# A change to a kernel

A Trainium2 kernel in Tile. Each change is traced through the code before it is run; then its result is given, and at the end why.

## The inputs

From the reference program:

~~~python
D_MODEL = 1024
BATCH = 1
SEQ = 256
DEPTH = 2
GRID_W = 64
CTX_LEN = 256
D_FF = 2816
CONV_WIDTH = 31
CONV_PAD = (CONV_WIDTH - 1) // 2
N_Q_HEADS = 16
N_KV_HEADS = 4
HEAD_DIM = 64
WINDOW = 128
BLOCK = 128
ROPE_BASE = 10000.0
NORM_EPS = 1e-6
N_MOD = 9
N_CONV_LAYERS = (DEPTH + 1) // 2
N_ATTN_LAYERS = DEPTH // 2
Q_DIM = N_Q_HEADS * HEAD_DIM
KV_DIM = N_KV_HEADS * HEAD_DIM
kernel_name = "hybrid_conv_swa_macaron_prefix_trunk"
_drawn_inputs = setup_inputs
def setup_inputs(seed: int = 0) -> dict:
    key = jax.random.key(seed)
    ks = jax.random.split(key, 32)
    f32 = jnp.float32
    def nrm(k, shape, s):
        return jax.random.normal(k, shape, f32) * s
    D, F = D_MODEL, D_FF
    NC, NA = N_CONV_LAYERS, N_ATTN_LAYERS
    return {
        "x": nrm(ks[0], (BATCH, SEQ, D), 1.0),
        "c": nrm(ks[1], (BATCH, D), 1.0),
        "ctx": nrm(ks[2], (BATCH, CTX_LEN, D), 1.0),
        "c_ctx": nrm(ks[3], (D,), 1.0),
        "norm_g": 1.0 + nrm(ks[4], (DEPTH, 3, D), 0.05),
        "ada_w": nrm(ks[5], (DEPTH, D, N_MOD * D), D ** -0.5),
        "ada_b": nrm(ks[6], (DEPTH, N_MOD * D), 0.02),
        "ffn1_wi": nrm(ks[7], (DEPTH, D, 2 * F), D ** -0.5),
        "ffn1_wo": nrm(ks[8], (DEPTH, F, D), F ** -0.5),
        "ffn2_wi": nrm(ks[9], (DEPTH, D, 2 * F), D ** -0.5),
        "ffn2_wo": nrm(ks[10], (DEPTH, F, D), F ** -0.5),
        "conv_pw1_w": nrm(ks[11], (NC, D, 2 * D), D ** -0.5),
        "conv_pw1_b": nrm(ks[12], (NC, 2 * D), 0.02),
        "conv_dw_w": nrm(ks[13], (NC, CONV_WIDTH, D), CONV_WIDTH ** -0.5),
        "conv_dw_b": nrm(ks[14], (NC, D), 0.02),
        "conv_ln_g": 1.0 + nrm(ks[15], (NC, D), 0.05),
        "conv_ln_b": nrm(ks[16], (NC, D), 0.02),
        "conv_pw2_w": nrm(ks[17], (NC, D, D), D ** -0.5),
        "conv_pw2_b": nrm(ks[18], (NC, D), 0.02),
        "attn_w_qkv": nrm(ks[19], (NA, D, Q_DIM + 2 * KV_DIM), D ** -0.5),
        "attn_w_o": nrm(ks[20], (NA, Q_DIM, D), Q_DIM ** -0.5),
        "attn_sink": nrm(ks[21], (NA, N_Q_HEADS), 1.0),
        "final_g": 1.0 + nrm(ks[22], (D,), 0.05),
    }
def setup_inputs(seed=0):
    import zlib
    import numpy as np
    out = dict(_drawn_inputs(seed))
    spreads = {}
    factors = {'conv_pw1_b': 8.0,
     'conv_dw_b': 5.915,
     'conv_ln_g': 2.692,
     'conv_ln_b': 7.995,
     'conv_pw2_b': 4.608,
     'attn_sink': 24.715}
    for name, (base, spread) in spreads.items():
        noise = np.random.default_rng([zlib.crc32(name.encode()), seed]).standard_normal(out[name].shape)
        drawn = base * np.exp(spread * noise) if base else spread * noise
        out[name] = __import__('jax').numpy.asarray(drawn.astype(out[name].dtype))
    for name, factor in factors.items():
        out[name] = (out[name] * factor).astype(out[name].dtype)
    return out
~~~

## The kernel

This version passes the check below.

~~~python
from contextlib import ExitStack
import numpy as np
import concourse.bass as bass
import concourse.tile as tile
from concourse import mybir
from concourse.masks import make_identity
from concourse._compat import with_exitstack
F32 = mybir.dt.float32
F32R = mybir.dt.float32r
BF16 = mybir.dt.bfloat16
AF = mybir.ActivationFunctionType
ALU = mybir.AluOpType
P = 128
D = 1024
CT = D // P
T = 256
NFF = 22
GROUPS = ((0, 8), (8, 15), (15, 22))
CW = 31
UW = T + CW - 1
EPS = 1e-6
NEG = -1.0e30
WARM = (24, 6, 4, 2, 6, 3, 6)
HP = 400
MS = {mybir.EngineType.SP, mybir.EngineType.PE}
LAT = slice(0, T)
CTX = slice(T, 2 * T)
SL = (LAT, CTX)
O_ADAB = 0
O_NG = O_ADAB + 144
O_PW1B = O_NG + 48
O_DWW = O_PW1B + 16
O_DWB = O_DWW + CT * CW
O_LNG = O_DWB + 8
O_LNB = O_LNG + 8
O_PW2B = O_LNB + 8
O_FG = O_PW2B + 8
O_CC = O_FG + 8
N_PAR = O_CC + 16
@with_exitstack
def trunk(ctx, tc, a, out):
    nc = tc.nc
    const = ctx.enter_context(tc.tile_pool(name="const", bufs=1))
    rawp = ctx.enter_context(tc.tile_pool(name="rawp", bufs=2))
    hip = ctx.enter_context(tc.tile_pool(name="hip", bufs=4))
    lop = ctx.enter_context(tc.tile_pool(name="lop", bufs=4))
    adap = ctx.enter_context(tc.tile_pool(name="adap", bufs=3))
    mp = ctx.enter_context(tc.tile_pool(name="mp", bufs=1))
    work = ctx.enter_context(tc.tile_pool(name="work", bufs=2))
    small = ctx.enter_context(tc.tile_pool(name="small", bufs=2))
    ps = ctx.enter_context(tc.tile_pool(name="ps", bufs=6, space=bass.MemoryType.PSUM))
    pn = ctx.enter_context(tc.tile_pool(name="pn", bufs=2, space=bass.MemoryType.PSUM))
    par = const.tile([P, N_PAR], F32, name="par")
    X = const.tile([P, CT, 2 * T], F32, name="X")
    HH = const.tile([P, CT, 2 * T], F32R, name="HH")
    HL = const.tile([P, CT, 2 * T], F32R, name="HL")
    HHf = HH.bitcast(F32)
    srow = const.tile([P, 2, D], F32, name="srow")
    junk = const.tile([P, D], BF16, name="junk")
    ident = const.tile([P, P], F32, name="ident")
    ones = const.tile([P, P], F32, name="ones")
    k1024 = const.tile([P, 1], F32, name="k1024")
    nhalf = const.tile([P, 4], F32, name="nhalf")
    scol = const.tile([P, CT, 32], F32, name="scol")
    cols = [const.tile([P, 72, 2], F32, name=f"cols{l}") for l in range(2)]
    sink = const.tile([P, 16], F32, name="sink")
    sink8 = const.tile([P, 16], F32, name="sink8")
    nc.sync.dma_start(out=par, in_=a["par"])
    make_identity(nc, ident)
    nc.vector.memset(ones, 1.0)
    nc.vector.memset(k1024, 1.0 / D)
    nc.vector.memset(nhalf, -0.5)
    nc.vector.memset(scol, 0.0)
    def pcol(off, i):
        return par[:, off + i:off + i + 1]
    stream = []
    got = []
    raws = []
    def fetch(n):
        while len(raws) < min(n, len(stream)):
            ap, sz, eng = stream[len(raws)]
            raw = rawp.tile([P, 2048], F32, tag="raw", name="raw")
            nc.sync.dma_start(out=raw[:, :sz], in_=ap)
            raws.append(raw)
    def load(n):
        while len(got) < min(n, len(stream)):
            i = len(got)
            fetch(i + 1)
            ap, sz, eng = stream[i]
            raw = raws[i]
            raws[i] = None
            hi = hip.tile([P, 2048], F32R, tag="hi", name="hi")
            lo = lop.tile([P, 2048], F32R, tag="lo", name="lo")
            hf = hi.bitcast(F32)
            h = sz // 2
            for q in (slice(0, h), slice(h, sz)):
                nc.scalar.activation(out=hi[:, q], in_=raw[:, q], func=AF.Copy)
                eng.tensor_tensor(out=lo[:, q], in0=raw[:, q], in1=hf[:, q], op=ALU.subtract)
            got.append((hi, lo))
    used = [0]
    def block(ahead=2):
        i = used[0]
        used[0] += 1
        load(i + 1 + ahead)
        b = got[i]
        got[i] = None
        return b
    def add(aps, pool=()):
        for k, (ap, sz) in enumerate(aps):
            stream.append((ap, sz, nc.gpsimd if k in pool else nc.vector))
    def add_ffn(l, w, pool):
        aps = []
        for gi, (lo_, hi_) in enumerate(GROUPS):
            aps += [(a[f"wi{w}_{l}"][j], 2048) for j in range(lo_, hi_)]
            aps += [(a[f"wo{w}_{l}_{gi}"][cp], 2 * (hi_ - lo_) * P) for cp in range(4)]
        add(aps, pool)
    EDGE = (0, 1, 2, 30, 31, 32, 33)
    add_ffn(0, 1, tuple(range(4, 30, 2)) + EDGE[3:] + (1, 2))
    add([(a["pw1"][i], 2048) for i in range(8)], range(8))
    add([(a["dwd"][k][:, :2048 - 128 * (k % 2)], 2048 - 128 * (k % 2)) for k in range(6)], range(6))
    add([(a["pw2"][i], 2048) for i in range(4)], range(4))
    add_ffn(0, 2, EDGE)
    add_ffn(1, 1, EDGE)
    add([(a["qkv"][i], 2048) for i in range(6)], (0, 1))
    add([(a["wo"][i], 2048) for i in range(4)])
    add_ffn(1, 2, EDGE)
    def mm3(o, wh, wl, xh, xl, first, last):
        nc.tensor.matmul(o, wh, xh, start=first, stop=False)
        nc.tensor.matmul(o, wh, xl, start=False, stop=False)
        nc.tensor.matmul(o, wl, xh, start=False, stop=last)
    def split(src, hi, lo, hif):
        nc.scalar.activation(out=hi, in_=src, func=AF.Copy)
        return nc.vector.tensor_tensor(out=lo, in0=src, in1=hif, op=ALU.subtract)
    todo = [(0, t) for t in range(16, 72)] + [(1, t) for t in range(72)]
    LATONLY = set((1, t) for t in range(40, 72))
    done = [0]
    def ada(n):
        for _ in range(n):
            if done[0] >= len(todo):
                return
            l, t = todo[done[0]]
            done[0] += 1
            wt = adap.tile([P, D], F32, tag="adaw", name="adaw")
            nc.sync.dma_start(out=wt, in_=a[f"adaT{l}"][t])
            for s in range(1 if (l, t) in LATONLY else 2):
                nc.vector.tensor_tensor_reduce(
                    out=junk, in0=wt, in1=srow[:, s, :], scale=1.0, scalar=pcol(O_ADAB, 72 * l + t),
                    op0=ALU.mult, op1=ALU.add, accum_out=cols[l][:, t, s:s + 1])
    def ada_until(l, t):
        while done[0] < len(todo) and todo[done[0]] <= (l, t - 1):
            ada(1)
    accj = const.tile([P, 2 * T], F32, name="accj")
    acc = [accj[:, SL[s]] for s in range(2)]
    def accum(s, c, first):
        if first:
            nc.scalar.activation(out=acc[s], in_=X[:, c, SL[s]], func=AF.Square)
        else:
            sq = work.tile([P, T], F32, tag="sq", name="sq")
            nc.scalar.activation(out=sq, in_=X[:, c, SL[s]], func=AF.Square)
            nc.vector.tensor_tensor(out=acc[s], in0=acc[s], in1=sq, op=ALU.add)
    def bcast(cl, dst):
        dg = small.tile([P, 2, P], F32, tag="dg", name="dg")
        nc.vector.tensor_tensor(out=dg, in0=ident[:, None, :].to_broadcast([P, 2, P]),
                                in1=cl[:, :, None].to_broadcast([P, 2, P]), op=ALU.mult)
        nc.tensor.matmul(dst[:, 0:2 * P], ones, dg.rearrange("p b k -> p (b k)"), start=True, stop=True)
    def rstd(s):
        pc = pn.tile([P, 512], F32, tag="pn", name="pn")
        for b in range(2):
            nc.tensor.matmul(pc[:, b:b + 1], acc[s][:, b * P:(b + 1) * P], k1024, start=True, stop=True)
        v = small.tile([P, 2], F32, tag="v", name="v")
        nc.vector.tensor_scalar(out=v, in0=pc[:, 0:2], scalar1=EPS, scalar2=None, op0=ALU.add)
        r = small.tile([P, 2], F32, tag="r", name="r")
        nc.gpsimd.tensor_tensor(out=r, in0=v, in1=nhalf[:, 0:2], op=ALU.pow)
        R = pn.tile([P, 512], F32, tag="pn", name="pn")
        bcast(r, R)
        return R
    coef = {}
    def coefs(l, i):
        if (l, i) not in coef:
            ada_until(l, 24 * i + 16)
            A = small.tile([P, CT, 2], F32, tag="A", name="A")
            ns = 1 if (l, i) == (1, 2) else 2
            for s in range(ns):
                nc.vector.scalar_tensor_tensor(
                    out=A[:, :, s], in0=cols[l][:, 24 * i + 8:24 * i + 16, s], scalar=1.0,
                    in1=par[:, O_NG + 24 * l + 8 * i:O_NG + 24 * l + 8 * i + 8], op0=ALU.add, op1=ALU.mult)
            coef[l, i] = A
        return coef[l, i]
    def norm(s, l, i):
        coefs(l, i)
        with tc.high_priority(offset=HP):
            R = rstd(s)
            for c in range(CT):
                modulate(s, c, l, i, R[:, :T])
    def modulate(s, c, l, i, R):
        t2 = work.tile([P, T], F32, tag="t2", name="t2")
        nc.vector.scalar_tensor_tensor(out=t2, in0=X[:, c, SL[s]], scalar=coef[l, i][:, c, s:s + 1], in1=R,
                                       op0=ALU.mult, op1=ALU.mult)
        sh = cols[l][:, 24 * i + c, s:s + 1]
        nc.scalar.activation(out=HH[:, c, SL[s]], in_=t2, func=AF.Identity, bias=sh, scale=1.0)
        nc.vector.scalar_tensor_tensor(out=HL[:, c, SL[s]], in0=t2, scalar=sh, in1=HHf[:, c, SL[s]],
                                       op0=ALU.add, op1=ALU.subtract)
    def hgate(l, i):
        ada_until(l, 24 * i + 24)
        g = small.tile([P, CT, 2], F32, tag="g", name="g")
        ns = 1 if (l, i) == (1, 2) else 2
        nc.vector.tensor_scalar(out=g[:, :, :ns], in0=cols[l][:, 24 * i + 16:24 * i + 24, :ns], scalar1=0.5,
                                scalar2=None, op0=ALU.mult)
        return g
    def residual(s, c, psrc, gate):
        return nc.vector.scalar_tensor_tensor(out=X[:, c, SL[s]], in0=psrc, scalar=gate, in1=X[:, c, SL[s]],
                                              op0=ALU.mult, op1=ALU.add)
    def ffn(l, i, streams, pre_ctx, mid, per_block, begun=None):
        w = 1 if i == 0 else 2
        both = slice(0, 2 * T) if len(streams) == 2 else LAT
        MH = mp.tile([P, CT, 2 * T], F32R, tag="mh", name="MH")
        ML = mp.tile([P, CT, 2 * T], F32R, tag="ml", name="ML")
        MHf = MH.bitcast(F32)
        order = [None]
        def paced():
            with tc.issue_after(order[0].ins):
                per_block()
        def glu(blk, kk, sl, inter):
            hi, lo = blk
            n = sl.stop - sl.start
            g = ps.tile([P, 512], F32, tag="ps", name="g")
            u = ps.tile([P, 512], F32, tag="ps", name="u")
            def one(dst, q, kt):
                o = (q * 8 + kt) * P
                mm3(dst[:, :n], hi[:, o:o + P], lo[:, o:o + P], HH[:, kt, sl], HL[:, kt, sl], kt == 0, kt == 7)
            if inter:
                for kt in range(CT):
                    one(g, 0, kt)
                    one(u, 1, kt)
            else:
                for kt in range(CT):
                    one(g, 0, kt)
                for kt in range(CT):
                    one(u, 1, kt)
            glu_end(g, u, kk, sl)
        def glu_end(g, u, kk, sl):
            n = sl.stop - sl.start
            sg = work.tile([P, 512], F32, tag="sg", name="sg")
            nc.scalar.activation(out=sg[:, :n], in_=g[:, :n], func=AF.Silu)
            mt = work.tile([P, 512], F32, tag="mt", name="mt")
            nc.vector.tensor_tensor(out=mt[:, :n], in0=sg[:, :n], in1=u[:, :n], op=ALU.mult)
            order[0] = split(mt[:, :n], MH[:, kk, sl], ML[:, kk, sl], MHf[:, kk, sl])
        def outp(blk, n, cp, sl, gate, last):
            hi, lo = blk
            w_ = sl.stop - sl.start
            for cc in range(2):
                c = 2 * cp + cc
                o_ = ps.tile([P, 512], F32, tag="ps", name="o")
                for kk in range(n):
                    o = (cc * n + kk) * P
                    mm3(o_[:, :w_], hi[:, o:o + P], lo[:, o:o + P], MH[:, kk, sl], ML[:, kk, sl], kk == 0, kk == n - 1)
                for s in streams:
                    if SL[s].start >= sl.start and SL[s].stop <= sl.stop:
                        order[0] = residual(s, c, o_[:, SL[s].start - sl.start:SL[s].stop - sl.start], gate[:, c, s:s + 1])
                        if last:
                            accum(s, c, c == 0)
        gate = None
        for gi, (j0, j1) in enumerate(GROUPS):
            j = j0
            if gi == 0 and begun:
                for k, (g, u) in enumerate(begun):
                    glu_end(g, u, k, both)
                j = j0 + len(begun)
                begun = g = u = None
            elif gi == 0:
                hb = [block(), block()]
                if len(streams) == 2:
                    for k in range(2):
                        glu(hb[k], k, LAT, k == 0)
                    pre_ctx()
                    for k in range(2):
                        glu(hb[k], k, CTX, k == 0)
                else:
                    for k in range(2):
                        glu(hb[k], k, LAT, k == 0)
                hb = None
                j = j0 + 2
            while j < j1:
                b = block()
                glu(b, j - j0, both, False)
                if j < j1 - 1:
                    paced()
                j += 1
            if gate is None:
                gate = hgate(l, i)
            last = gi == 2
            two = last and len(streams) == 2
            for cp in range(2 if two else 4):
                b = block()
                outp(b, j1 - j0, cp, both, gate, last)
                if not last:
                    paced()
            if two:
                b = [block(), block()]
                for cp in (2, 3):
                    outp(b[cp - 2], j1 - j0, cp, LAT, gate, True)
                mid()
                for cp in (2, 3):
                    outp(b[cp - 2], j1 - j0, cp, CTX, gate, True)
            b = None
    NFF0 = 3
    R0 = work.tile([P, 2, T], F32, tag="mt", name="R0")
    sel = const.tile([P, 2], F32, name="sel")
    A0 = small.tile([P, CT, 2], F32, tag="A", name="A")
    coef[0, 0] = A0
    b1 = const.tile([P, CT], F32, name="b1")
    gu = [[ps.tile([P, 512], F32, tag="ps", name="gu") for _ in range(2)] for _ in range(NFF0)]
    chunks = []
    def warm(n):
        w_ = pn.tile([P, 512], F32, tag="pn", name="warm")
        for _ in range(n):
            nc.tensor.matmul(w_[:, 0:P], ones, ident, start=True, stop=True)
    def load_chunk():
        j = len(chunks)
        if j in (0, 2, 6):
            big.append(mp.tile([P, 2, CT, 256], F32, tag=("mh", "ml", None, "mh")[j // 2], name="ch"))
        if j == 4:
            ch = [srow[:, q].rearrange("p (k n) -> p k n", n=256) for q in range(2)]
        elif j == 5:
            ch = [adap.tile([P, 4, 256], F32, tag="adaw", name="chh") for _ in range(2)]
        else:
            ch = [big[-1][:, j % 2, 4 * q:4 * q + 4] for q in range(2)]
        if j in (4, 5):
            for q in range(2):
                nc.sync.dma_start(out=ch[q], in_=a["ada0"][j][:, 4 * q:4 * q + 4])
        else:
            nc.sync.dma_start(out=big[-1][:, j % 2], in_=a["ada0"][j])
        chunks.append(ch)
    asbs = {}
    def cols_a(c):
        pa = pn.tile([P, 512], F32, tag="pn", name="pa")
        for k in range(2):
            for q in range(4):
                kt = 2 * q + k
                nc.tensor.matmul(pa[32 * q:32 * q + 32, 0:256], scol[:, kt, :], chunks[c][kt // 4][:, kt % 4], start=k == 0,
                                 stop=k == 1)
        asb = work.tile([P, 512], F32, tag="sg", name="asb")
        i_ = nc.scalar.activation(out=asb[:, 0:256], in_=pa[:, 0:256], func=AF.Copy)
        if c == 5:
            with tc.issue_after(i_.ins):
                load(4)
        asbs[c] = (pa, asb)
    def cols_b(c):
        pa, asb = asbs.pop(c)
        for b in range(2):
            nc.tensor.matmul(pa[:, 256 + 2 * b:258 + 2 * b], asb[:, b * P:(b + 1) * P], sel, start=True, stop=True)
        nc.vector.tensor_scalar(out=A0[:, c, :], in0=pa[:, 258:260], scalar1=b1[:, c:c + 1], scalar2=pcol(O_NG, c),
                                op0=ALU.add, op1=ALU.mult)
        nc.vector.tensor_scalar(out=cols[0][:, c, :], in0=pa[:, 256:258], scalar1=pcol(O_ADAB, c), scalar2=None, op0=ALU.add)
    def modulate2(c):
        t2 = [work.tile([P, T], F32, tag=g, name="t2") for g in ("t2", "sq")]
        sh = [cols[0][:, c, s:s + 1] for s in range(2)]
        for s in range(2):
            nc.vector.scalar_tensor_tensor(out=t2[s], in0=X[:, c, SL[s]], scalar=A0[:, c, s:s + 1], in1=R0[:, s],
                                           op0=ALU.mult, op1=ALU.mult)
        for s in range(2):
            nc.scalar.activation(out=HH[:, c, SL[s]], in_=t2[s], func=AF.Identity, bias=sh[s], scale=1.0)
            nc.vector.scalar_tensor_tensor(out=HL[:, c, SL[s]], in0=t2[s], scalar=sh[s], in1=HHf[:, c, SL[s]],
                                           op0=ALU.add, op1=ALU.subtract)
    def first_mm(c, k):
        hi, lo = hb[k]
        for q in range(2):
            o = (q * 8 + c) * P
            mm3(gu[k][q], hi[:, o:o + P], lo[:, o:o + P], HH[:, c, :], HL[:, c, :], c == 0, c == 7)
    big, hb = [], []
    with tc.manual_schedule(engines=MS):
        nc.scalar.activation(out=scol[:, :, 0:2], in_=par[:, O_CC:O_CC + 16].rearrange("p (t s) -> p t s", s=2),
                             func=AF.Silu)
        nc.vector.tensor_scalar(out=b1, in0=par[:, O_ADAB + 8:O_ADAB + 16], scalar1=1.0, scalar2=None, op0=ALU.add)
        nc.vector.tensor_tensor(out=sel, in0=ident[:, 0:2], in1=ident[:, 32:34], op=ALU.add)
        for q in (2, 3):
            nc.vector.tensor_tensor(out=sel, in0=sel, in1=ident[:, 32 * q:32 * q + 2], op=ALU.add)
        for s in range(2):
            nc.sync.dma_start(out=X[:, :, SL[s]], in_=a["x"][s])
        load_chunk()
        for s in range(2):
            xx = (hip, lop)[s].tile([P, CT, T], F32, tag=("hi", "lo")[s], name="xx")
            nc.scalar.activation(out=xx, in_=X[:, :, SL[s]], func=AF.Square)
            nc.vector.tensor_reduce(out=acc[s], in_=xx.rearrange("p c t -> p t c"), axis=mybir.AxisListType.X, op=ALU.add)
        fetch(1)
        load_chunk()
        fetch(2)
        pc = pn.tile([P, 512], F32, tag="pn", name="pn")
        for b in range(4):
            if b % 2 == 0:
                warm(WARM[b // 2])
            nc.tensor.matmul(pc[:, b:b + 1], accj[:, b * P:(b + 1) * P], k1024, start=True, stop=True)
        r = const.tile([P, 4], F32, name="r0")
        nc.vector.tensor_scalar(out=r, in0=pc[:, 0:4], scalar1=EPS, scalar2=None, op0=ALU.add)
        nc.gpsimd.tensor_tensor(out=r, in0=r, in1=nhalf, op=ALU.pow)
        cols_a(0)
        warm(WARM[2])
        Rp = pn.tile([P, 512], F32, tag="pn", name="pn")
        for s in range(2):
            bcast(r[:, 2 * s:2 * s + 2], Rp[:, SL[s]])
        nc.scalar.activation(out=R0, in_=Rp.rearrange("p (s t) -> p s t", t=T), func=AF.Copy)
        Rp = xx = pc = None
        warm(WARM[3])
        cols_b(0)
        modulate2(0)
        hb.append(block(ahead=0))
        load_chunk()
        fetch(3)
        for _ in range(3):
            load_chunk()
        cols_a(1)
        warm(WARM[4])
        first_mm(0, 0)
        warm(WARM[5])
        cols_b(1)
        modulate2(1)
        hb.append(block(ahead=0))
        cols_a(2)
        warm(WARM[6])
        first_mm(1, 0)
        cols_b(2)
        modulate2(2)
        first_mm(0, 1)
        hb.append(block(ahead=0))
        first_mm(1, 1)
        load_chunk()
        load_chunk()
        fetch(4)
        cols_a(3)
        first_mm(2, 0)
        cols_b(3)
        modulate2(3)
        first_mm(2, 1)
        for c in range(3):
            first_mm(c, 2)
        for c in range(3, 8):
            if c + 1 < 8:
                cols_a(c + 1)
            first_mm(c, 0)
            if c + 1 < 8:
                cols_b(c + 1)
                modulate2(c + 1)
            for k in (1, 2):
                first_mm(c, k)
        nc.sync.dma_start(out=srow[:, 0, :], in_=a["c"].broadcast_to([P, D]))
        nc.sync.dma_start(out=srow[:, 1, :], in_=a["cctx"].broadcast_to([P, D]))
        nc.sync.dma_start(out=sink, in_=a["sink"].broadcast_to([P, 16]))
        nc.scalar.activation(out=srow, in_=srow, func=AF.Silu)
        nc.vector.tensor_scalar(out=sink8, in0=sink, scalar1=8.0, scalar2=None, op0=ALU.mult)
    chunks = big = hb = None
    ffn(0, 0, (0, 1), pre_ctx=None, mid=lambda: norm(0, 0, 1), per_block=lambda: ada(2 + (done[0] % 5 == 0)), begun=gu)
    Dt = mp.tile([P, CT, 2 * T], F32, tag="mh", name="Dt")
    U = mp.tile([P, CT, 2, UW], F32, tag="ml", name="U")
    nc.gpsimd.memset(U[:, :, :, 0:15], 0.0)
    nc.gpsimd.memset(U[:, :, :, 15 + T:UW], 0.0)
    SK = adap.tile([P, 2, 2 * T], F32, tag="adaw", name="SK")
    S1, K0 = SK[:, 0], SK[:, 1]
    def pw1(blk, c, sl, inter):
        hi, lo = blk
        n = sl.stop - sl.start
        u = ps.tile([P, 512], F32, tag="ps", name="u")
        g = ps.tile([P, 512], F32, tag="ps", name="g")
        def one(dst, q, kt):
            o = (q * 8 + kt) * P
            mm3(dst[:, :n], hi[:, o:o + P], lo[:, o:o + P], HH[:, kt, sl], HL[:, kt, sl], kt == 0, kt == 7)
        if inter:
            for kt in range(CT):
                one(u, 0, kt)
                one(g, 1, kt)
        else:
            for kt in range(CT):
                one(u, 0, kt)
            for kt in range(CT):
                one(g, 1, kt)
        with tc.high_priority(offset=HP):
            sg = work.tile([P, 512], F32, tag="sg", name="sg")
            nc.scalar.activation(out=sg[:, :n], in_=g[:, :n], func=AF.Sigmoid, bias=pcol(O_PW1B, 8 + c), scale=1.0)
            for s in range(2):
                if SL[s].start >= sl.start and SL[s].stop <= sl.stop:
                    q = slice(SL[s].start - sl.start, SL[s].stop - sl.start)
                    nc.vector.scalar_tensor_tensor(out=U[:, c, s, 15:15 + T], in0=u[:, q], scalar=pcol(O_PW1B, c), in1=sg[:, q],
                                                   op0=ALU.add, op1=ALU.mult)
    def wk(c, k):
        return pcol(O_DWW, c * CW + k)
    def dview(c, a_, b_):
        return Dt[:, c, a_ * T:b_ * T].rearrange("p (s t) -> p s t", t=T)
    def stats(c, a_, b_):
        q = slice(a_ * T, b_ * T)
        d = Dt[:, c, q]
        if c == 0:
            nc.vector.tensor_copy(out=S1, in_=d)
            nc.scalar.activation(out=accj, in_=d, func=AF.Square)
        else:
            nc.vector.tensor_tensor(out=S1[:, q], in0=S1[:, q], in1=d, op=ALU.add)
            sq = work.tile([P, 512], F32, tag="sg", name="sqj")
            nc.scalar.activation(out=sq[:, q], in_=d, func=AF.Square)
            nc.vector.tensor_tensor(out=accj[:, q], in0=accj[:, q], in1=sq[:, q], op=ALU.add)
    def taps_v(c, a_, b_):
        A_ = dview(c, a_, b_)
        Bt = work.tile([P, 512], F32, tag="mt", name="B")
        B_ = Bt[:, a_ * T:b_ * T].rearrange("p (s t) -> p s t", t=T)
        def src(k):
            return U[:, c, a_:b_, k:k + T]
        nc.scalar.activation(out=A_, in_=src(0), func=AF.Identity, scale=wk(c, 0), bias=pcol(O_DWB, c))
        if c in (0, 2):
            nc.scalar.activation(out=B_, in_=src(1), func=AF.Copy, scale=wk(c, 1))
        else:
            nc.vector.scalar_tensor_tensor(out=B_, in0=src(1), scalar=wk(c, 1),
                                           in1=K0[:, a_ * T:b_ * T].rearrange("p (s t) -> p s t", t=T),
                                           op0=ALU.mult, op1=ALU.subtract)
            yield
        for k in range(2, CW):
            d = A_ if k % 2 == 0 else B_
            nc.vector.scalar_tensor_tensor(out=d, in0=src(k), scalar=wk(c, k), in1=d, op0=ALU.mult, op1=ALU.add)
            yield
        nc.vector.tensor_tensor(out=A_, in0=A_, in1=B_, op=ALU.add)
        if c == 0:
            return
        if c == 2:
            nc.vector.tensor_tensor(out=Dt[:, c, :], in0=Dt[:, c, :], in1=K0, op=ALU.subtract)
        yield
        stats(c, a_, b_)
    def taps_02():
        yield from taps_v(0, 0, 2)
        pk = pn.tile([P, 512], F32, tag="pn", name="pn")
        nc.tensor.matmul(pk, ones, Dt[:, 0, :], start=True, stop=True)
        g2_ = taps_v(2, 0, 2)
        for _ in range(5):
            next(g2_)
            yield
        nc.scalar.activation(out=K0, in_=pk, func=AF.Copy, scale=1.0 / P)
        for _ in range(2):
            next(g2_)
            yield
        nc.vector.tensor_tensor(out=Dt[:, 0, :], in0=Dt[:, 0, :], in1=K0, op=ALU.subtract)
        stats(0, 0, 2)
        yield from g2_
    def taps_p(c, a_, b_):
        n = b_ - a_
        A_ = dview(c, a_, b_)
        nc.scalar.activation(out=A_, in_=U[:, c, a_:b_, 0:T], func=AF.Identity, scale=wk(c, 0), bias=pcol(O_DWB, c))
        for k0 in range(1, CW, 2):
            pr = adap.tile([P, 2, 2, T], F32, tag="adaw", name="pr")
            for k in (k0, k0 + 1):
                nc.scalar.activation(out=pr[:, k - k0, :n], in_=U[:, c, a_:b_, k:k + T], func=AF.Copy, scale=wk(c, k))
            for q in range(2):
                nc.gpsimd.tensor_tensor(out=A_, in0=A_, in1=pr[:, q, :n], op=ALU.add)
            yield
        q = slice(a_ * T, b_ * T)
        nc.gpsimd.tensor_tensor(out=Dt[:, c, q], in0=Dt[:, c, q], in1=K0[:, q], op=ALU.subtract)
        stats(c, a_, b_)
    class Queue:
        def __init__(self):
            self.gens = []
        def pump(self, n):
            while n > 0 and self.gens:
                try:
                    next(self.gens[0])
                    n -= 1
                except StopIteration:
                    self.gens.pop(0)
    qv, qp = Queue(), Queue()
    UHL = []
    def split_u(c):
        if not UHL:
            UHL.append(hip.tile([P, 3, 2, UW], F32R, tag="hi", name="UH"))
            UHL.append(lop.tile([P, 3, 2, UW], F32R, tag="lo", name="UL"))
        uh, ul = (z[:, c - 5] for z in UHL)
        with tc.high_priority(offset=HP):
            split(U[:, c], uh, ul, UHL[0].bitcast(F32)[:, c - 5])
    def taps_t(c, a_, b_, halves):
        n = (b_ - a_) * T
        o_ = ps.tile([P, 512], F32, tag="ps", name="o")
        ov = o_[:, :n].rearrange("p (s t) -> p s t", t=T)
        uh, ul = (z[:, c - 5, a_:b_] for z in UHL)
        for hb in range(2):
            hi, lo = halves(hb)
            for kk in range(16 - hb):
                k = 16 * hb + kk
                mm3(ov, hi[:, kk * P:(kk + 1) * P], lo[:, kk * P:(kk + 1) * P], uh[:, :, k:k + T], ul[:, :, k:k + T],
                    k == 0, k == CW - 1)
        q = slice(a_ * T, b_ * T)
        nc.vector.scalar_tensor_tensor(out=Dt[:, c, q], in0=o_[:, :n], scalar=pcol(O_DWB, c), in1=K0[:, q],
                                       op0=ALU.add, op1=ALU.subtract)
        stats(c, a_, b_)
    def ln(s):
        with tc.high_priority(offset=HP):
            pc = pn.tile([P, 512], F32, tag="pn", name="pn")
            for b in range(2):
                nc.tensor.matmul(pc[:, b:b + 1], S1[:, s * T + b * P:s * T + (b + 1) * P], k1024, start=True, stop=True)
                nc.tensor.matmul(pc[:, 2 + b:3 + b], acc[s][:, b * P:(b + 1) * P], k1024, start=True, stop=True)
            st = small.tile([P, 4], F32, tag="st", name="st")
            nc.vector.tensor_copy(out=st, in_=pc[:, 0:4])
            v = small.tile([P, 2], F32, tag="v", name="v")
            nc.vector.tensor_tensor(out=v, in0=st[:, 0:2], in1=st[:, 0:2], op=ALU.mult)
            nc.vector.scalar_tensor_tensor(out=v, in0=st[:, 2:4], scalar=EPS, in1=v, op0=ALU.add, op1=ALU.subtract)
            r = small.tile([P, 2], F32, tag="r", name="r")
            nc.gpsimd.tensor_tensor(out=r, in0=v, in1=nhalf[:, 0:2], op=ALU.pow)
            mr = small.tile([P, 2], F32, tag="mr", name="mr")
            nc.vector.tensor_tensor(out=mr, in0=st[:, 0:2], in1=r, op=ALU.mult)
            R = pn.tile([P, 512], F32, tag="pn", name="pn")
            bcast(r, R)
            bcast(mr, R[:, T:])
            for c in range(CT):
                t2 = work.tile([P, T], F32, tag="t2", name="t2")
                nc.vector.tensor_tensor(out=t2, in0=Dt[:, c, SL[s]], in1=R[:, :T], op=ALU.mult)
                nc.vector.tensor_tensor(out=t2, in0=t2, in1=R[:, T:], op=ALU.subtract)
                y = work.tile([P, T], F32, tag="sq", name="sq")
                nc.scalar.activation(out=y, in_=t2, func=AF.Silu, scale=pcol(O_LNG, c), bias=pcol(O_LNB, c))
                split(y, HH[:, c, SL[s]], HL[:, c, SL[s]], HHf[:, c, SL[s]])
    def proj(blk, cp, s, gate, bias, rh=None, rl=None):
        hi, lo = blk
        for cc in range(2):
            c = 2 * cp + cc
            o_ = ps.tile([P, 512], F32, tag="ps", name="o")
            for kt in range(CT):
                o = (cc * 8 + kt) * P
                xh, xl = (HH[:, kt, SL[s]], HL[:, kt, SL[s]]) if rh is None else (rh[:, kt], rl[:, kt])
                mm3(o_[:, :T], hi[:, o:o + P], lo[:, o:o + P], xh, xl, kt == 0, kt == 7)
            if bias is None:
                residual(s, c, o_[:, :T], gate[:, c, s:s + 1])
            else:
                y = work.tile([P, 512], F32, tag="mt", name="y")[:, :T]
                nc.scalar.activation(out=y, in_=o_[:, :T], func=AF.Identity, bias=pcol(bias, c), scale=1.0)
                residual(s, c, y, gate[:, c, s:s + 1])
            accum(s, c, c == 0)
    hb = [block(), block()]
    for c in range(2):
        pw1(hb[c], c, LAT, c == 0)
    norm(1, 0, 1)
    for c in range(2):
        pw1(hb[c], c, CTX, c == 0)
    hb = None
    qv.gens += [taps_02(), taps_v(3, 0, 2), taps_v(4, 0, 2)]
    qp.gens += [taps_p(1, 0, 2)]
    for c in range(2, CT):
        b = block(ahead=2 if c < 6 else 1)
        qp.pump(2)
        qv.pump(13)
        pw1(b, c, slice(0, 2 * T), False)
        if c >= 5:
            split_u(c)
    b = None
    def halves(hb):
        blk = block(ahead=2)
        qv.pump(13)
        qp.pump(1)
        return blk
    taps_t(5, 0, 1, halves)
    taps_t(6, 0, 2, halves)
    tb = [block(ahead=2 - k) for k in range(2)]
    taps_t(7, 0, 1, lambda hb: tb[hb])
    qv.pump(1000)
    qp.pump(1000)
    for _ in taps_v(5, 1, 2):
        pass
    ln(0)
    taps_t(7, 1, 2, lambda hb: tb[hb])
    tb = None
    UHL.clear()
    ln(1)
    ada_until(0, 72)
    g2 = cols[0][:, 40:48, :]
    pb = [block(ahead=3 - k) for k in range(4)]
    for cp in range(4):
        proj(pb[cp], cp, 0, g2, O_PW2B)
    norm(0, 0, 2)
    for cp in range(4):
        proj(pb[cp], cp, 1, g2, O_PW2B)
    pb = None
    ffn(0, 2, (0, 1), pre_ctx=lambda: norm(1, 0, 2), mid=lambda: norm(0, 1, 0), per_block=lambda: ada(1))
    ffn(1, 0, (0, 1), pre_ctx=lambda: norm(1, 1, 0), mid=lambda: norm(0, 1, 1), per_block=lambda: ada(2))
    cst = rawp.tile([P, 2048], F32, tag="raw", name="cst")
    nc.sync.dma_start(out=cst[:, :1536], in_=a["cst"])
    msk = cst[:, 0:1024].rearrange("p (b k) -> p b k", b=2)
    cosT, sinT = cst[:, 1024:1280], cst[:, 1280:1536]
    QH = mp.tile([P, 4096], F32R, tag="mh", name="QH")
    QL = mp.tile([P, 4096], F32R, tag="ml", name="QL")
    QHf = QH.bitcast(F32)
    norm(1, 1, 1)
    def rope(src, o):
        t = work.tile([P, T], F32, tag="sq", name="sq")
        nc.vector.stream_shuffle(out=t, in_=src, mask=[j ^ 16 for j in range(32)])
        t2 = work.tile([P, T], F32, tag="t2", name="t2")
        nc.vector.tensor_tensor(out=t2, in0=src, in1=cosT, op=ALU.mult)
        nc.vector.tensor_tensor(out=t, in0=t, in1=sinT, op=ALU.mult)
        nc.vector.tensor_tensor(out=t2, in0=t2, in1=t, op=ALU.add)
        split(t2, QH[:, o:o + T], QL[:, o:o + T], QHf[:, o:o + T])
    def qblock(b_):
        hi, lo = block(ahead=2 if b_ < 2 else 1)
        for q in range(2):
            o_ = ps.tile([P, 512], F32, tag="ps", name="o")
            for kt in range(CT):
                o = (q * 8 + kt) * P
                mm3(o_[:, :T], hi[:, o:o + P], lo[:, o:o + P], HH[:, kt, LAT], HL[:, kt, LAT], kt == 0, kt == 7)
            rope(o_[:, :T], (2 * b_ + q) * T)
    qblock(0)
    qblock(1)
    hi, lo = block()
    for q in range(2):
        o_ = ps.tile([P, 512], F32, tag="ps", name="o")
        for kt in range(CT):
            o = (q * 8 + kt) * P
            mm3(o_, hi[:, o:o + P], lo[:, o:o + P], HH[:, kt, :], HL[:, kt, :], kt == 0, kt == 7)
        k0 = 2048 + q * 512
        rope(o_[:, :T], k0)
        split(o_[:, T:], QH[:, k0 + T:k0 + 512], QL[:, k0 + T:k0 + 512], QHf[:, k0 + T:k0 + 512])
    hi, lo = block(ahead=1)
    for tb in range(4):
        o_ = ps.tile([P, 512], F32, tag="ps", name="o")
        for kt in range(CT):
            tk = slice(tb * P, (tb + 1) * P)
            o = kt * T
            mm3(o_[:, :T], HH[:, kt, tk], HL[:, kt, tk], hi[:, o:o + T], lo[:, o:o + T], kt == 0, kt == 7)
        v0 = 3072 + tb * T
        split(o_[:, :T], QH[:, v0:v0 + T], QL[:, v0:v0 + T], QHf[:, v0:v0 + T])
    hi = lo = None
    OH = hip.tile([P, CT, T], F32R, tag="hi", name="OH")
    OL = lop.tile([P, CT, T], F32R, tag="lo", name="OL")
    OHf = OH.bitcast(F32)
    Ss, dens, PT = {}, {}, {}
    def scores(u):
        t, h = u // 2, u % 2
        i = t // 4
        S = adap.tile([P, 2, 512], F32, tag="adaw", name="S")
        Ss[u] = S
        rows = slice(64 * h, 64 * h + 64)
        kh, kl = (z[rows, 2048 + i * 512:2560 + i * 512] for z in (QH, QL))
        mx = small.tile([P, 2], F32, tag="mx", name="mx")
        for qb in range(2):
            sc = ps.tile([P, 512], F32, tag="ps", name="sc")
            q0 = t * T + qb * P
            mm3(sc, QH[rows, q0:q0 + P], QL[rows, q0:q0 + P], kh, kl, True, True)
            nc.vector.tensor_tensor_reduce(
                out=S[:, qb, :], in0=sc, in1=msk[:, qb, :], scale=1.0, scalar=sink8[:, u:u + 1],
                op0=ALU.add, op1=ALU.max, accum_out=mx[:, qb:qb + 1])
        nb = small.tile([P, 2], F32, tag="nb", name="nb")
        nc.vector.tensor_scalar(out=nb, in0=mx, scalar1=-0.125, scalar2=None, op0=ALU.mult)
        den = small.tile([P, 2], F32, tag="den", name="den")
        for qb in range(2):
            nc.scalar.activation(out=S[:, qb, :], in_=S[:, qb, :], func=AF.Exp, scale=0.125,
                                 bias=nb[:, qb:qb + 1], accum_out=den[:, qb:qb + 1])
        es = small.tile([P, 2], F32, tag="es", name="es")
        nc.scalar.activation(out=es, in_=nb, func=AF.Exp, bias=sink[:, u:u + 1], scale=1.0)
        nc.vector.tensor_tensor(out=den, in0=den, in1=es, op=ALU.add)
        nc.vector.reciprocal(out=den, in_=den)
        for qb in range(2):
            nc.gpsimd.tensor_scalar(out=S[:, qb, :], in0=S[:, qb, :], scalar1=den[:, qb:qb + 1], scalar2=0.0,
                                    op0=ALU.mult, op1=ALU.add)
    def weights_t(u):
        t, h = u // 2, u % 2
        if h == 0:
            PT[t] = (hip.tile([P, 4, 512], F32R, tag="hi", name="PTH"), lop.tile([P, 4, 512], F32R, tag="lo", name="PTL"))
        PTHf = PT[t][0].bitcast(F32)
        S = Ss.pop(u)
        for qb in range(2):
            pt = ps.tile([P, 512], F32, tag="ps", name="pt")
            for kb in range(4):
                nc.tensor.transpose(out=pt[:, kb * P:(kb + 1) * P], in_=S[:, qb, kb * P:(kb + 1) * P], identity=ident)
            q0 = h * T + qb * P
            ptv = pt.rearrange("p (k q) -> p k q", k=4)
            split(ptv, PT[t][0][:, :, q0:q0 + P], PT[t][1][:, :, q0:q0 + P], PTHf[:, :, q0:q0 + P])
    def values(t):
        i = t // 4
        PH, PL = PT.pop(t)
        o_ = ps.tile([P, 512], F32, tag="ps", name="o")
        for kb in range(4):
            v0 = 3072 + kb * T + i * P
            mm3(o_, QH[:, v0:v0 + P], QL[:, v0:v0 + P], PH[:, kb, :], PL[:, kb, :], kb == 0, kb == 3)
        for h in range(2):
            rows = slice(64 * h, 64 * h + 64)
            split(o_[rows, h * T:(h + 1) * T], OH[rows, t], OL[rows, t], OHf[rows, t])
    scores(0)
    scores(1)
    for u in range(16):
        if u + 2 < 16:
            scores(u + 2)
        if u == 0:
            qblock(2)
        if u == 2:
            qblock(3)
        weights_t(u)
        if u % 2 == 0 and u:
            values(u // 2 - 1)
    values(7)
    g2 = cols[1][:, 40:48, :]
    ada_until(1, 48)
    for cp in range(4):
        b = block()
        proj(b, cp, 0, g2, None, OH, OL)
    norm(0, 1, 2)
    ffn(1, 2, (0,), pre_ctx=None, mid=None, per_block=lambda: ada(1))
    R = rstd(0)
    for q in range(2):
        O = adap.tile([P, 4, T], F32, tag="adaw", name="O")
        for c in range(4):
            nc.vector.scalar_tensor_tensor(out=O[:, c], in0=X[:, 4 * q + c, LAT], scalar=pcol(O_FG, 4 * q + c), in1=R[:, :T],
                                           op0=ALU.mult, op1=ALU.mult)
        nc.sync.dma_start(out=out[:, 4 * q:4 * q + 4], in_=O)
def _cols(v):
    return np.asarray(v).reshape(-1, P).T
def _lhs(w, tiles):
    k = w.shape[0] // P
    w = w.reshape(k, P, -1, P)[:, :, tiles]
    return w.transpose(1, 2, 0, 3).reshape(P, -1)
def _rope_consts():
    pos = np.arange(T)
    inv = (np.float32(10000.0) ** (-np.arange(16, dtype=np.float32) / np.float32(16))).astype(np.float32)
    row = (pos // 64).astype(np.float32)
    col = (pos % 64).astype(np.float32)
    ang = np.stack([row[:, None] * inv, col[:, None] * inv], axis=1)
    cos, sin = np.cos(ang), np.sin(ang)
    C = np.zeros((64, T), np.float32)
    S = np.zeros((64, T), np.float32)
    for ax in range(2):
        for hf in range(2):
            d = ax * 32 + hf * 16
            C[d:d + 16] = cos[:, ax].T
            S[d:d + 16] = sin[:, ax].T if hf else -sin[:, ax].T
    return np.concatenate([C, C]), np.concatenate([S, S])
def _consts():
    i = np.arange(P)[:, None, None] + P * np.arange(2)[None, :, None]
    j = np.arange(512)[None, None, :]
    m = np.where((j < T) & (np.abs(i - j) > 128), np.float32(NEG), np.float32(0)).astype(np.float32)
    C, S = _rope_consts()
    return np.concatenate([m.reshape(P, 1024), C, S], axis=1).astype(np.float32)
def _arrays(i):
    i = {k: np.asarray(v) for k, v in i.items()}
    a = {}
    xx = np.concatenate([i["x"][0], i["ctx"][0]], axis=0).T
    a["x"] = xx.reshape(CT, P, 2, T).transpose(2, 1, 0, 3)
    a["c"] = i["c"].reshape(1, D)
    a["cctx"] = i["c_ctx"].reshape(1, D)
    cc = np.stack([i["c"][0], i["c_ctx"]], axis=1).reshape(CT, P, 2).transpose(1, 0, 2).reshape(P, 16)
    a["par"] = np.concatenate([
        _cols(i["ada_b"].reshape(-1)), _cols(i["norm_g"].reshape(-1)), _cols(i["conv_pw1_b"][0]),
        i["conv_dw_w"][0].reshape(CW, CT, P).transpose(2, 1, 0).reshape(P, CT * CW), _cols(i["conv_dw_b"][0]),
        _cols(i["conv_ln_g"][0]), _cols(i["conv_ln_b"][0]), _cols(i["conv_pw2_b"][0]), _cols(i["final_g"]), cc], axis=1)
    a["ada0"] = i["ada_w"][0][:, :2048].reshape(CT, P, 2, CT, P).transpose(3, 1, 0, 2, 4).reshape(CT, P, CT, 256)
    for l in range(2):
        a[f"adaT{l}"] = i["ada_w"][l].T.reshape(72, P, D)
        for w in (1, 2):
            wi = i[f"ffn{w}_wi"][l].reshape(CT, P, 2, NFF, P)
            a[f"wi{w}_{l}"] = wi.transpose(3, 1, 2, 0, 4).reshape(NFF, P, 2048)
            wo = i[f"ffn{w}_wo"][l]
            for g, (j0, j1) in enumerate(GROUPS):
                a[f"wo{w}_{l}_{g}"] = np.stack([_lhs(wo[j0 * P:j1 * P], [2 * q, 2 * q + 1]) for q in range(4)])
    a["pw1"] = np.stack([_lhs(i["conv_pw1_w"][0], [c, 8 + c]) for c in range(8)])
    dwd = np.zeros((3, 2, P, 16, P), np.float32)
    for c in range(3):
        for k in range(CW):
            dwd[c, k // 16, np.arange(P), k % 16, np.arange(P)] = i["conv_dw_w"][0, k, (5 + c) * P:(6 + c) * P]
    a["dwd"] = dwd.reshape(6, P, 2048)
    a["pw2"] = np.stack([_lhs(i["conv_pw2_w"][0], [2 * q, 2 * q + 1]) for q in range(4)])
    heads = [4 * (2 * (t // 4) + h) + t % 4 for t in range(8) for h in range(2)]
    wq = i["attn_w_qkv"][0]
    q = wq[:, :1024].reshape(D, 16, 64)[:, heads].reshape(D, 1024)
    blocks = [_lhs(q, [2 * b, 2 * b + 1]) for b in range(4)]
    blocks[2:2] = [_lhs(wq[:, 1024:1280], [0, 1]), wq[:, 1280:].reshape(CT, P, T).transpose(1, 0, 2).reshape(P, 2048)]
    a["qkv"] = np.stack(blocks)
    wo = i["attn_w_o"][0].reshape(16, 64, D)[heads].reshape(D, D)
    a["wo"] = np.stack([_lhs(wo, [2 * q, 2 * q + 1]) for q in range(4)])
    a["sink"] = i["attn_sink"][0][heads].reshape(1, 16)
    a["cst"] = _consts()
    return {k: np.ascontiguousarray(v) for k, v in a.items()}
def _build(nc, arrays):
    aps = {k: nc.dram_tensor(f"in_{k}", v.shape, mybir.dt.from_np(v.dtype), kind="ExternalInput").ap()
           for k, v in arrays.items()}
    out = nc.dram_tensor("out_0", (P, CT, T), F32, kind="ExternalOutput").ap()
    with tile.TileContext(nc, schedule_with_timeline_sim=True) as tc:
        trunk(tc, aps, out)
def kernel(**inputs):
    import concourse.bacc as _bacc
    from concourse.bass_utils import run_bass_kernel_spmd as _run
    arrays = _arrays(inputs)
    nc = _bacc.Bacc("TRN2", target_bir_lowering=False, num_devices=1)
    _build(nc, arrays)
    r = _run(nc, [{f"in_{k}": v for k, v in arrays.items()}], core_ids=[0])
    o = np.asarray(r.results[0]["out_0"])
    return np.ascontiguousarray(o.transpose(2, 1, 0).reshape(1, T, D))
~~~

## The check

Each version is built for the chip and then run in the instruction-level simulator with its race detector on. The run must end, and the outputs must be finite and agree with the reference within bounds. A version can fail by a data race, a semaphore race, a deadlock, NaN or inf, wrong values, a read of memory that it has not written, or a refusal by the build. The simulator fills memory that was never written with NaN and refuses most reads of bytes that still belong to an earlier tile. Tile gives a tile its slot at its first write; tiles of one tag take their slots in the order in which the code first writes them, while other ready work may be reordered; a deadlock over slots is found when the kernel is built.

## Change 1, to the kernel above

~~~diff
--- before.py
+++ after.py
@@ -129,8 +129,8 @@
         nc.tensor.matmul(o, wh, xl, start=False, stop=False)
         nc.tensor.matmul(o, wl, xh, start=False, stop=last)
     def split(src, hi, lo, hif):
-        nc.scalar.activation(out=hi, in_=src, func=AF.Copy)
-        return nc.vector.tensor_tensor(out=lo, in0=src, in1=hif, op=ALU.subtract)
+        i_ = nc.scalar.activation(out=hi, in_=src, func=AF.Copy)
+        return i_, nc.vector.tensor_tensor(out=lo, in0=src, in1=hif, op=ALU.subtract)
     todo = [(0, t) for t in range(16, 72)] + [(1, t) for t in range(72)]
     LATONLY = set((1, t) for t in range(40, 72))
     done = [0]
@@ -244,7 +244,7 @@
             nc.scalar.activation(out=sg[:, :n], in_=g[:, :n], func=AF.Silu)
             mt = work.tile([P, 512], F32, tag="mt", name="mt")
             nc.vector.tensor_tensor(out=mt[:, :n], in0=sg[:, :n], in1=u[:, :n], op=ALU.mult)
-            order[0] = split(mt[:, :n], MH[:, kk, sl], ML[:, kk, sl], MHf[:, kk, sl])
+            order[0] = split(mt[:, :n], MH[:, kk, sl], ML[:, kk, sl], MHf[:, kk, sl])[1]
         def outp(blk, n, cp, sl, gate, last):
             hi, lo = blk
             w_ = sl.stop - sl.start
@@ -484,7 +484,13 @@
         return pcol(O_DWW, c * CW + k)
     def dview(c, a_, b_):
         return Dt[:, c, a_ * T:b_ * T].rearrange("p (s t) -> p s t", t=T)
+    pend, late = [], []
     def stats(c, a_, b_):
+        pend.append((c, a_, b_))
+        while late and pend:
+            with tc.issue_after(late[0]):
+                stats_now(*pend.pop(0))
+    def stats_now(c, a_, b_):
         q = slice(a_ * T, b_ * T)
         d = Dt[:, c, q]
         if c == 0:
@@ -567,7 +573,7 @@
             UHL.append(lop.tile([P, 3, 2, UW], F32R, tag="lo", name="UL"))
         uh, ul = (z[:, c - 5] for z in UHL)
         with tc.high_priority(offset=HP):
-            split(U[:, c], uh, ul, UHL[0].bitcast(F32)[:, c - 5])
+            return split(U[:, c], uh, ul, UHL[0].bitcast(F32)[:, c - 5])[0]
     def taps_t(c, a_, b_, halves):
         n = (b_ - a_) * T
         o_ = ps.tile([P, 512], F32, tag="ps", name="o")
~~~

### Trace

1. The diff, hunk by hunk.
 - `split`: the ScalarE copy is now held as `i_`, and the function returns a pair `(i_, tensor_tensor)`. Buffers and operands are the same.
 - `glu_end`: takes `[1]` of that pair into `order[0]`.
 - `stats`: new lists `pend, late = [], []`. `stats` now appends to `pend`, and drains it in a `while late and pend` loop under `tc.issue_after(late[0])`. The old body becomes `stats_now`. It touches `S1` (half of `SK`, tag "adaw"), `accj`, tag "sg" of `work`, and reads `Dt`.
 - `split_u`: returns element `[0]` of `split`. It writes the `UHL` tiles only, and reads `U`.

2. Return type of `split`. Does any caller still use the old single value? The callers are `glu_end`, `split_u`, `ln`, `rope`, the K and V code of the attention layer, `weights_t` and `values`. Only `glu_end` and `split_u` use the result. `glu_end` takes `[1]`, which is the same VectorE instruction as before, so `order[0].ins` in `paced` resolves as it did. `outp` sets `order[0]` from `residual`, which is untouched. This closes: the instructions emitted by `split` are identical.

3. `split_u` return value. The caller is `if c >= 5: split_u(c)` in the pw1 loop, for c = 5, 6, 7. The result is dropped there. No list receives it, so the returned ScalarE instruction goes nowhere. The code is legal Python and emits the same two instructions.

4. Who fills `late`? The drain condition is `while late and pend:`. `late` is created empty at `pend, late = [], []`. The remaining places that name it in this version are the loop condition and `late[0]`. No `late.append`, `late +=` or `late.extend` stands in the diff's added lines, and the original kernel has no name `late`. The pw1 loop does not do it: it still reads `split_u(c)` with no assignment. So `late` stays `[]` for the whole trace.

5. The loop run by hand. The calls to `stats` come in this code: `stats(0, 0, 2)` in `taps_02`, `stats(c, a_, b_)` at the end of `taps_v` for c = 2, 3, 4 and for (5, 1, 2), in `taps_p` for c = 1, and in `taps_t` for (5,0,1), (6,0,2), (7,0,1), (7,1,2).
 - First call, (0,0,2): `pend` has 1 entry, `late` is empty, and the loop body runs 0 times.
 - A middle call, (6,0,2): `pend` grows, and 0 trips are made.
 - Last call, (7,1,2): `pend` has 9 or so entries (0, 2, 3, 4, 1, 5a, 6, 7a, 5b, 7b give 10), and 0 trips are made.
 The count is 10, not 9: channels 5 and 7 are each split in two halves. Nothing after `taps_t(7, 1, 2, ...)` touches `pend`. `stats_now` is therefore never called.

6. What was written only in `stats_now`? `nc.vector.tensor_copy(out=S1, in_=d)` and `nc.vector.tensor_tensor(out=S1[:, q], in0=S1[:, q], ...)` are the only writers of `S1`. `S1, K0 = SK[:, 0], SK[:, 1]` are two halves of one tile `[P, 2, 512]` in fp32. `S1` covers bytes 0 to 2047 of each partition in the tile, and `K0` covers bytes 2048 to 4095. Is there a writer of the first half under another name? `SK` itself appears only in its `tile` call and that line. `K0` is written by `nc.scalar.activation(out=K0, in_=pk, ...)`, which covers only the second half. So `S1` has no writer left.

7. Who reads `S1`? In `ln(0)`: `nc.tensor.matmul(pc[:, b:b + 1], S1[:, s * T + b * P:s * T + (b + 1) * P], k1024, ...)` for b = 0 and 1, columns 0..127 and 128..255; in `ln(1)`, columns 256..383 and 384..511. The tile does own a slot by then, because the `K0` activation gives `SK` its slot at first write. Could that slot hold clean data by luck? Pool `adap` has three slots of tag "adaw", each `D` fp32 = 4096 bytes per partition, the same size as `SK`. They carried `chh` halves, the streamed `adaw` rows of `ada` during the first ffn, and `pr` tiles. So the first 2048 bytes under `S1` hold bytes of an earlier tile. The read in `ln(0)` meets bytes of another tile that `SK` never wrote, which the check refuses.

8. `accj`. Is this a second unwritten read? `accj` is a const tile written at the start by `tensor_reduce` and later by `accum` in `outp` of the first ffn. With `stats_now` gone, `ln` would read the sums of squares of X instead of those of Dt. Those bytes are written, so this is a wrong value only, finite. It would come at the second matmul of the same `b` iteration, `acc[s][:, b * P:(b + 1) * P]`, one instruction after the `S1` read.

9. Did the removal drop an ordering that something else needs? `stats_now` read `Dt`, which `ln` also reads, and Tile tracks that dependence itself. The "sg" slots lose the `sqj` users, which only loosens the ring. The "adaw" ring keeps its order of first writes: `pr` tiles and the `K0` write into `SK`, whose last reader of any part remains. `SK` with only its `K0` half written still frees after its last accessor, so no cycle over slots appears. `pump` counts are unaffected, since `stats` has no `yield` in it.

10. Build refusal. Are any operands new? None are emitted. `tc.issue_after(late[0])` would have been handed an instruction, but it is never entered, so its argument type does not matter. Space: two Python lists, no tile. Closed.

11. Weighing. The fault is certain on every schedule: `stats_now` is unreachable because `late` is never filled, so `S1` has no producer, and TensorE in `ln(0)` reads the first half of `SK`, which holds leftovers of an earlier "adaw" tile. The stale `accj` sums come after it, and were the `S1` read not refused, the layer norm would be wrong. The forecast is that the run stops at the read of `S1`, by a read of memory not written by its tile.

Verdict before the run: it reads memory that it has not written, or goes out of bounds (chance of passing: 2 in 100).

### Result

The version read memory that it had not written, or went out of bounds.

~~~text
RuntimeError: Attempt to read data for sbuf tensor SK_2954 (id: 303) accessed memory that's potentially conflicting with
  - pr_3328 (line 549, id: 336)
~~~

## Trying a fix

Steps 4 to 7 found this fault: `SK_2954` is the tile whose `S1` half lost its writers, and `pr_3328` is the earlier "adaw" tile whose bytes remain there. The repair must fill `late` with an instruction, so the result that step 3 saw dropped is kept.

~~~diff
--- before.py
+++ after.py
@@ -646,5 +646,6 @@
         pw1(b, c, slice(0, 2 * T), False)
         if c >= 5:
-            split_u(c)
+            u_ = split_u(c)
+    late.append(u_.ins)
     b = None
     def halves(hb):
~~~

After channel 7's split, `late` holds one instruction. The next `stats` call drains `pend` in order, so channel 0 still starts the sums, and every later call drains at once, before `ln` reads. The new edges point back to a ScalarE copy that depends on no statistics, so no cycle appears. The "sg" squares move behind the pw1 sigmoids. The remaining risk is a slot or scheduling fault that the first stop hid; it looks small. Chance of passing: 88 in 100.

The patched version passed the check.

The run confirms the cause. The patch cures the fault, including the stale sums of `accj`, though it was not run on a chip. The `Square` activations of channels 0 and 2 lose their chance to overlap the end of the pw1 loop, since they now wait behind channel 7's split. That delay is what the change set out to do. No other printed place needs mending.

## Why change 1 failed

The rule comes from the check: most reads of bytes that still belong to an earlier tile are refused, as was the read of `S1` in `ln(0)`. A write to the `K0` half gives the tile its slot and makes nothing of the `S1` half readable. Before the change each `stats` call ran its body directly, so both sums were written before `ln` read them. A chip would be harmed: by the code, the layer norm would use leftover bytes as its mean and stale squares of `X`.

The trace in hindsight. The forecast was right. Steps 4 to 7 decided it: no line fills `late`, and `S1` loses its writers while `K0` still gives `SK` a slot. The result settles what step 7 left open among the earlier holders of the slot, since the message names a `pr` tile. The second fault, the stale sums of step 8, was masked by the refusal and never showed in a run; the patched version lacks it, because the drained `stats_now(0, 0, 2)` rewrites `accj` before `ln` reads it.

To carry over. When a change moves work into a deferred list, find the line that fills the flag or list which triggers the drain, and check that the drain runs before the first read that needs what the deferred code writes, also where another half of the same tile, or an older value of the same bytes, is written elsewhere.
